# Start-up modulation slabs moved wholly onto TensorE: the chunk loop, its semaphore thresholds and the shared step counter

A Trainium2 kernel in raw Bass, reviewed for correctness before it was run.

## The reference

~~~python
import math
import jax, jax.numpy as jnp
from jax import lax
import numpy as np
D_MODEL = 2048
BATCH = 1
SEQ = 256
DEPTH = 2
HEAD_DIM = 128
N_ATTN_HEADS = D_MODEL // (2 * HEAD_DIM)
N_CONV_GROUPS = D_MODEL // (2 * HEAD_DIM)
D_ATTN = N_ATTN_HEADS * HEAD_DIM
D_CONV = N_CONV_GROUPS * HEAD_DIM
D_MIX = D_ATTN + D_CONV
D_IN = 3 * D_ATTN + 3 * D_CONV
SPLIT_POINTS = (D_ATTN, 2 * D_ATTN, 3 * D_ATTN, 3 * D_ATTN + D_CONV, 3 * D_ATTN + 2 * D_CONV)
D_FF = 4 * D_MODEL
CONV_WIDTH = 3
DILATED_CONFIGS = ((128, 1), (512, 4), (2048, 16))
BAND_BLOCK = 128
ROPE_THETA = 10000.0
DEEPNORM_ALPHA = (2 * DEPTH) ** 0.25
DEEPNORM_BETA = (8 * DEPTH) ** -0.25
MOD_SCALE = 0.1
LN_EPS = 1e-5
RMS_EPS = 1e-6
NEG_INF = -1e30
kernel_name = "hymba_dilated_attn_shortconv_deepnorm_adaln"
def _layer_norm(x, g, b):
    xf = x.astype(jnp.float32)
    mu = jnp.mean(xf, axis=-1, keepdims=True)
    var = jnp.mean(jnp.square(xf - mu), axis=-1, keepdims=True)
    y = (xf - mu) * lax.rsqrt(var + LN_EPS) * g.astype(jnp.float32) + b.astype(jnp.float32)
    return y.astype(x.dtype)
def _group_rms_norm(x, g):
    b, s, d = x.shape
    xf = x.astype(jnp.float32).reshape(b, s, d // HEAD_DIM, HEAD_DIM)
    xf = xf * lax.rsqrt(jnp.mean(jnp.square(xf), axis=-1, keepdims=True) + RMS_EPS)
    return (xf.reshape(b, s, d) * g.astype(jnp.float32)).astype(x.dtype)
def _rotary(t):
    s, dh = t.shape[2], t.shape[3]
    inv_freq = ROPE_THETA ** (-jnp.arange(0, dh, 2, dtype=jnp.float32) / dh)
    ang = jnp.arange(s, dtype=jnp.float32)[:, None] * inv_freq[None, :]
    cos = jnp.concatenate([jnp.cos(ang), jnp.cos(ang)], axis=-1)
    sin = jnp.concatenate([jnp.sin(ang), jnp.sin(ang)], axis=-1)
    tf = t.astype(jnp.float32)
    t1, t2 = jnp.split(tf, 2, axis=-1)
    rot = jnp.concatenate([-t2, t1], axis=-1)
    return (tf * cos + rot * sin).astype(t.dtype)
def _dilated_branch(q, k, v, window, dilation):
    b, h, s, dh = q.shape
    span = window // dilation
    seg = s // dilation
    nblk = -(-seg // BAND_BLOCK)
    pad = nblk * BAND_BLOCK - seg
    def to_blocks(t):
        t = t.reshape(b, h, seg, dilation, dh).transpose(0, 1, 3, 2, 4)
        t = jnp.pad(t, ((0, 0), (0, 0), (0, 0), (0, pad), (0, 0)))
        return t.reshape(b, h, dilation, nblk, BAND_BLOCK, dh)
    def with_prev(t):
        prev = jnp.pad(t[:, :, :, :-1], ((0, 0), (0, 0), (0, 0), (1, 0), (0, 0), (0, 0)))
        return jnp.concatenate([prev, t], axis=4)
    qb = to_blocks(q)
    kk = with_prev(to_blocks(k))
    vv = with_prev(to_blocks(v))
    scores = jnp.einsum('bhrnqd,bhrnkd->bhrnqk', qb, kk,
                        preferred_element_type=jnp.float32) * (dh ** -0.5)
    qi = jnp.arange(BAND_BLOCK)[:, None]
    kj = jnp.arange(2 * BAND_BLOCK)[None, :]
    dist = BAND_BLOCK + qi - kj
    band = (dist >= 0) & (dist <= span)
    has_prev = (jnp.arange(nblk)[:, None, None] > 0) | (kj[None] >= BAND_BLOCK)
    valid = band[None] & has_prev
    scores = jnp.where(valid, scores, NEG_INF)
    lse = jax.nn.logsumexp(scores, axis=-1)
    probs = jnp.exp(scores - lse[..., None])
    out = jnp.einsum('bhrnqk,bhrnkd->bhrnqd', probs, vv.astype(jnp.float32))
    out = out.reshape(b, h, dilation, nblk * BAND_BLOCK, dh)[:, :, :, :seg]
    out = out.transpose(0, 1, 3, 2, 4).reshape(b, h, s, dh)
    lse = lse.reshape(b, h, dilation, nblk * BAND_BLOCK)[..., :seg]
    lse = lse.transpose(0, 1, 3, 2).reshape(b, h, s)
    return out, lse
def _dilated_mixture(q, k, v):
    outs, lses = [], []
    for window, dilation in DILATED_CONFIGS:
        o, l = _dilated_branch(q, k, v, window, dilation)
        outs.append(o)
        lses.append(l)
    weights = jax.nn.softmax(jnp.stack(lses, axis=0), axis=0)
    return jnp.sum(weights[..., None] * jnp.stack(outs, axis=0), axis=0)
def _causal_short_conv(h, w):
    s = h.shape[1]
    hp = jnp.pad(h, ((0, 0), (CONV_WIDTH - 1, 0), (0, 0)))
    return sum(w[i] * hp[:, i:i + s] for i in range(CONV_WIDTH))
def setup_inputs(seed: int = 0) -> dict:
    key = jax.random.key(seed)
    ks = jax.random.split(key, 16)
    f32 = jnp.float32
    col_scale = jnp.ones((D_IN,), f32).at[2 * D_ATTN:3 * D_ATTN].set(DEEPNORM_BETA)
    return {
        "x": jax.random.normal(ks[0], (BATCH, SEQ, D_MODEL), f32),
        "c": jax.random.normal(ks[1], (BATCH, D_MODEL), f32),
        "w_in": jax.random.normal(ks[2], (DEPTH, D_MODEL, D_IN), f32) * (D_MODEL ** -0.5) * col_scale,
        "conv_w": jax.random.normal(ks[3], (DEPTH, CONV_WIDTH, D_CONV), f32) * (CONV_WIDTH ** -0.5),
        "mix_norm_g": 1.0 + 0.02 * jax.random.normal(ks[4], (DEPTH, D_MIX), f32),
        "w_out": jax.random.normal(ks[5], (DEPTH, D_MIX, D_MODEL), f32) * (D_MIX ** -0.5) * DEEPNORM_BETA,
        "w_mod": jax.random.normal(ks[6], (DEPTH, D_MODEL, 6 * D_MODEL), f32) * (D_MODEL ** -0.5) * MOD_SCALE,
        "b_mod": 0.01 * jax.random.normal(ks[7], (DEPTH, 6 * D_MODEL), f32),
        "ln1_g": 1.0 + 0.02 * jax.random.normal(ks[8], (DEPTH, D_MODEL), f32),
        "ln1_b": 0.01 * jax.random.normal(ks[9], (DEPTH, D_MODEL), f32),
        "w_ff1": jax.random.normal(ks[10], (DEPTH, D_MODEL, D_FF), f32) * (D_MODEL ** -0.5) * DEEPNORM_BETA,
        "w_ff2": jax.random.normal(ks[11], (DEPTH, D_FF, D_MODEL), f32) * (D_FF ** -0.5) * DEEPNORM_BETA,
        "ln2_g": 1.0 + 0.02 * jax.random.normal(ks[12], (DEPTH, D_MODEL), f32),
        "ln2_b": 0.01 * jax.random.normal(ks[13], (DEPTH, D_MODEL), f32),
    }
def reference(x, c, w_in, conv_w, mix_norm_g, w_out, w_mod, b_mod,
              ln1_g, ln1_b, w_ff1, w_ff2, ln2_g, ln2_b):
    b, s, _ = x.shape
    cond = jax.nn.silu(c)
    def heads(t):
        return t.reshape(b, s, N_ATTN_HEADS, HEAD_DIM).transpose(0, 2, 1, 3)
    for l in range(DEPTH):
        mod = cond @ w_mod[l] + b_mod[l]
        sh1, sc1, g1, sh2, sc2, g2 = jnp.split(mod[:, None, :], 6, axis=-1)
        u = x * (1.0 + sc1) + sh1
        proj = u @ w_in[l]
        q, k, v, gate_b, gate_c, h_in = jnp.split(proj, SPLIT_POINTS, axis=-1)
        attn = _dilated_mixture(_rotary(heads(q)), _rotary(heads(k)), heads(v))
        attn = attn.transpose(0, 2, 1, 3).reshape(b, s, D_ATTN).astype(x.dtype)
        conv = gate_b * _causal_short_conv(gate_c * h_in, conv_w[l])
        mixed = _group_rms_norm(jnp.concatenate([attn, conv], axis=-1), mix_norm_g[l])
        x = _layer_norm(DEEPNORM_ALPHA * x + (1.0 + g1) * (mixed @ w_out[l]), ln1_g[l], ln1_b[l])
        u = x * (1.0 + sc2) + sh2
        ff = jnp.square(jax.nn.relu(u @ w_ff1[l])) @ w_ff2[l]
        x = _layer_norm(DEEPNORM_ALPHA * x + (1.0 + g2) * ff, ln2_g[l], ln2_b[l])
    return x
_drawn_inputs = setup_inputs
def setup_inputs(seed=0):
    import zlib
    import numpy as np
    out = dict(_drawn_inputs(seed))
    spreads = {}
    factors = {'mix_norm_g': 5.493, 'ln1_b': 3.199, 'ln2_b': 3.284}
    for name, (base, spread) in spreads.items():
        noise = np.random.default_rng([zlib.crc32(name.encode()), seed]).standard_normal(out[name].shape)
        drawn = base * np.exp(spread * noise) if base else spread * noise
        out[name] = __import__('jax').numpy.asarray(drawn.astype(out[name].dtype))
    for name, factor in factors.items():
        out[name] = (out[name] * factor).astype(out[name].dtype)
    return out
~~~

## The kernel before

This version passed the check below.

Parts that the change does not touch are left out, as marked.

~~~python
from contextlib import ExitStack
import numpy as np
import concourse.bass as bass
from concourse import mybir
F32 = mybir.dt.float32
F32R = mybir.dt.float32r
ALU = mybir.AluOpType
ACT = mybir.ActivationFunctionType
AX_X = mybir.AxisListType.X
P = 128
D = 2048
SEQ = 256
T = SEQ // P
DEPTH = 2
HEADS = 8
FF = 4 * D
LN_EPS, RMS_EPS, NEG_INF = 1e-5, 1e-6, -1e30
ALPHA = float((2 * DEPTH) ** 0.25)
SCALE = float(P) ** -0.5
KC = D // P
GK = 2
GROUPS = KC // GK
NCOL = 512
GW = GK * NCOL
AHEAD = 4
RAW = 4
MODS = 4
U_IN = (6 * D // 2) // NCOL
U_OUT = D // NCOL
U_MIX = U_IN + U_OUT
BLOCKS = FF // D
U_LAYER = U_MIX + 2 * BLOCKS * (D // NCOL)
SLAB = 1024
SC = SLAB // P
SLABS = DEPTH * 6 * D // SLAB
START_SLABS = 2 * D // SLAB
MIX_SLABS = (6, 4)
FF_SLABS = (8, 2)
MIXER_AT = [8 * U_LAYER * layer for layer in range(DEPTH)]
FF_AT = [8 * (U_LAYER * layer + U_MIX) for layer in range(DEPTH)]
FF_UNITS = 8 * BLOCKS
# ... lines 42 to 54 left out
MOD_AT = mod_positions()
SPLITS = 56
HID_J = 2
QK_END = [[(19, 21), (31, 39)], [(7, 15), (31, 39)]]
Q_AT = [[22, 34], [10, 34]]
K_AT = [[25, 42], [18, 42]]
HEAD_AT = [[[27 + 2 * h for h in range(4)], [44 + 2 * h for h in range(4)]],
           [[20 + 2 * h for h in range(4)], [44 + 2 * h for h in range(4)]]]
O_AT = [[43, 59], [35, 59]]
Z_AT = [66, 90]
B_AT = [72, 96]
SSQ_AT = [74, 98]
R_AT = [76, 100]
TAKEN = set()
# ... lines 69 to 73 left out
GATE_SLABS = {12 * layer + 6 * part + 4 + half: (2 * layer + part, half)
              for layer in range(DEPTH) for part in range(2) for half in range(2)}
RED_NOT_BEFORE = {16: MIXER_AT[1] + 8, 17: MIXER_AT[1] + 12}
def red_positions():
    out = {}
    for i in range(SLABS - START_SLABS):
        n = START_SLABS + i
        p = max(MOD_AT[KC * (i + 1) - 1] + 2, RED_NOT_BEFORE.get(n, 0))
        while p in TAKEN or p in out:
            p += 1
        out[p] = n
    return out
RED_AT = red_positions()
NORM_ORDER = [(0, 0), (0, 1), (1, 0), (1, 1), (0, 2), (1, 2), (0, 3), (1, 3)]
EARLY = GROUPS - AHEAD
START_UNITS = 3
START_SHARE = START_SLABS * KC // 2
START_LABELS = GK * START_UNITS
START_LAST = START_LABELS * START_SLABS - START_LABELS - 1
def start_order(p):
    q, i = divmod(p, START_LABELS)
    return i // GK, GK * q + i % GK
def transpose_jobs():
    at, n = {}, 0
    def add(name, count):
        nonlocal n
        at[name] = n
        n += count
    for layer in range(DEPTH):
        modded = layer < DEPTH - 1
        if layer:
            add(("fill", 2 * layer), 8)
# ... lines 106 to 123 left out
def build(nc, x, cond_c, ln_cols, w_in, w_out, w_ff1, w_ff2, w_mod, b_mod, b_rows, conv_w, mix_g, ln1_g, ln1_b,
          ln2_g, ln2_b, cos, sin, mask, ident, out):
    JOB = transpose_jobs()
    ctx = ExitStack()
    with ctx:
        def sb(name, shape, dt=F32):
            return ctx.enter_context(nc.sbuf_tensor(name, shape, dt))
        def sem(name):
            return ctx.enter_context(nc.semaphore(name))
# ... lines 133 to 141 left out
        mod_raw = sb("mod_raw", [P, MODS, SLAB])
        mod_acc = sb("mod_acc", [P, 2, SLAB])
        utmp = sb("utmp", [P, 2, 2 * SEQ])
        Z = sb("Z", [P, 8200])
# ... lines 146 to 149 left out
        S = Z[:, 0:768].rearrange("p (s n) -> p s n", s=2)
        PT = Z[:, 768:1536].rearrange("p (s n) -> p s n", s=2)
        rtmp = Z[:, 1536:2048]
        A = Z[:, 2048:3072].rearrange("p (t n) -> p t n", t=T)
        B = Z[:, 3072:4096].rearrange("p (t n) -> p t n", t=T)
        V = Z[:, 4096:5120].rearrange("p (t n) -> p t n", t=T)
        KT = Z[:, 5120:6144].rearrange("p (h n) -> p h n", h=4)
        Y = KT
        ZT = Z[:, 6144:7176].rearrange("p (h n) -> p h n", h=4)
        QT = Z[:, 6144:7168].rearrange("p (h n) -> p h n", h=4)
        O = Z[:, 7176:8200].rearrange("p (t n) -> p t n", t=T)
        idn = sb("idn", [P, P])
        cs = sb("cs", [P, T, 64])
        sn = sb("sn", [P, T, 64])
        nsn = sb("nsn", [P, T, 64])
        msk = sb("msk", [P, 3 * P])
        ones = sb("ones", [P, 2])
        zero = sb("zero", [P, 1])
        junk = sb("junk", [P, T, P])
        mod_col = sb("mod_col", [P, SLABS * SC])
        mod_b = sb("mod_b", [P, SLABS * SC])
        mixg = sb("mixg", [P, DEPTH * KC])
        cw = sb("cw", [P, DEPTH * 3 * 8])
# ... lines 173 to 190 left out
        banks = [ctx.enter_context(nc.psum_tensor(f"bank{i}", [P, NCOL], F32)) for i in range(8)]
        pacc = [banks[0:2], banks[2:4]]
        tb = banks[4:6]
        sbank, obank = banks[6], banks[7]
        c_in = sem("c_in")
        first_in = sem("first_in")
        small_in = sem("small_in")
        chunk_used = sem("chunk_used")
        sum_done = sem("sum_done")
        sum_read = sem("sum_read")
        turn_done = sem("turn_done")
        turn_read = sem("turn_read")
        x_in = [sem(f"x_in{q}") for q in range(START_SLABS)]
        raw_in = [sem(f"raw_in{j}") for j in range(RAW)]
        start_in = [sem(f"start_in{j}") for j in range(8)]
# ... lines 206 to 210 left out
        pair_used = sem("pair_used")
        mod_used = sem("mod_used")
        cond_exp = sem("cond_exp")
        cond_ready = sem("cond_ready")
# ... lines 215 to 259 left out
            return fill // 2 * SPLITS + fill % 2 * 16 + n
        def wait_job(eng, n):
            eng.wait_ge(t_done, n + 1)
        @block.sync
        def _(sp):
            sp.dma_start(cc_in[:], cond_c).then_inc(c_in, 16)
            sp.dma_start(idn[:], ident).then_inc(first_in, 16)
            sp.dma_start(mod_b[:], b_mod).then_inc(first_in, 16)
            def load_x(q):
                sl = slice(q * NCOL, (q + 1) * NCOL)
                sp.dma_start(xt[:, :, sl], x.rearrange("(t p) n -> p t n", p=P)[:, :, sl]).then_inc(x_in[q], 16)
            load_x(0)
            small = [(cs[:], cos), (sn[:], sin), (msk[:], mask), (mixg[:], mix_g), (cw[:], conv_w), (lnc[:], ln_cols)]
            for dst, src in small:
                sp.dma_start(dst, src).then_inc(small_in, 16)
            sp.wait_ge(mod_used, 4)
            def load(weights, row, unit, j, free=True):
                slot = j % RAW
                if free:
                    sp.wait_ge(lo_ready, 8 * unit + (j - RAW + 1))
                sp.dma_start(raw[:, slot:slot + 1, :],
                             weights[bass.ds(row, 1), :, :].rearrange("a p n -> p a n")).then_inc(raw_in[slot], 16)
            for layer in range(DEPTH):
                base = U_LAYER * layer
                if layer == 0:
                    for j in range(GROUPS):
                        load(w_in, j, 0, j, free=j >= RAW)
                        if j in (3, 5, 7):
                            load_x(j // 2)
                first = 1 if layer == 0 else 0
                with sp.Fori(first, U_IN) as u:
                    for j in range(GROUPS):
                        load(w_in, (u + layer * U_IN) * GROUPS + j, u + base, j)
                with sp.Fori(0, U_OUT) as u:
                    for j in range(GROUPS):
                        load(w_out, (u + layer * U_OUT) * GROUPS + j, u + (base + U_IN), j)
                with sp.Fori(0, BLOCKS) as b:
                    for half, weights in enumerate((w_ff1, w_ff2)):
                        for u in range(4):
                            for j in range(GROUPS):
                                load(weights, (b * 4 + (layer * 4 * BLOCKS + u)) * GROUPS + j,
                                     b * 8 + (base + U_MIX + 4 * half + u), j)
            for i in range(4 * T):
                t, s = divmod(i, 4)
                sp.wait_ge(x_ready, 4 * (2 * DEPTH - 1) + i + 1)
                sl = slice(s * NCOL, (s + 1) * NCOL)
                sp.dma_start(out[t * P:(t + 1) * P, sl], xt[:, t, sl]).then_inc(stored, 16)
            sp.wait_ge(stored, 16 * 4 * T)
        @block.gpsimd
        def _(pool):
            def chunk(row):
                return w_mod[bass.ds(row, 1), :, :].rearrange("a p n -> p a n")
            for k in range(8):
                pool.dma_start(start_raw[:, k:k + 1, :], chunk(k)).then_inc(start_in[k], 16)
            with pool.Fori(1, 2 * START_SLABS) as r:
                for k in range(8):
                    if k % 2:
                        pool.wait_ge(chunk_used, 4 * r + ((k - 1) // 2 - 3))
                    else:
                        pool.wait_ge(mod_used, 4 * r + (k // 2 - 3))
                    pool.dma_start(start_raw[:, k:k + 1, :], chunk(r * 8 + k)).then_inc(start_in[k], 16)
            first = START_SLABS * KC
            for k in range(MODS):
                pool.dma_start(mod_raw[:, k:k + 1, :], chunk(first + k)).then_inc(mod_in[k], 16)
            def normalise(fill):
                for t in range(T):
                    pool.wait_ge(norm_ready, 2 * (fill - 1) + t + 1)
                    for s in (2, 3):
                        sl = xt[:, t, s * NCOL:(s + 1) * NCOL]
                        nc.gpsimd.tensor_scalar(sl, sl, rst[:, t:t + 1], nmu[:, t:t + 1], ALU.mult,
                                                ALU.add).then_inc(xhat_pool, 1)
            ends, q = [], 0
            for count in (MIX_SLABS[0], FF_SLABS[0], MIX_SLABS[1]):
                q += count * KC
                ends.append(q // MODS + 1)
            ends.append((SLABS - START_SLABS) * KC // MODS)
            start = 1
            for i, end in enumerate(ends):
                with pool.Fori(start, end) as r:
                    for k in range(MODS):
                        pool.wait_ge(mod_used, MODS * r + (START_SHARE + k - MODS + 1))
                        pool.dma_start(mod_raw[:, k:k + 1, :], chunk(r * MODS + (first + k))).then_inc(mod_in[k], 16)
                if i < 3:
                    normalise(i + 1)
                start = end
        @block.scalar
        def _(act):
            step = [0]
            def sync(ins):
                ins.then_inc(act_step, 1)
                step[0] += 1
                act.wait_ge(act_step, step[0])
            def prepare(unit, j, first=False):
                act.wait_ge(raw_in[j % RAW], unit * (16 * GROUPS // RAW) + 16 * (j // RAW + 1))
                if not first:
# ... lines 355 to 358 left out
            def split(n, slot, job, bank, dst, chunk, affine=None):
                wait_job(act, job)
                if affine is None:
                    act.wait_ge(split_ready, n - 1)
                    nc.scalar.activation(utmp[:, slot, :], tb[bank][:], ACT.Copy).then_inc(t_read[bank], 1)
                else:
                    if not (isinstance(n, int) and n < 2):
                        act.wait_ge(split_ready, n - 1)
                    for c in range(2):
                        scale, bias = affine(chunk + c)
                        ins = nc.scalar.activation(utmp[:, slot, c * SEQ:(c + 1) * SEQ],
                                                   tb[bank][:, c * SEQ:(c + 1) * SEQ], ACT.Identity,
                                                   bias=bias, scale=scale)
                    ins.then_inc(t_read[bank], 1)
# ... lines 373 to 375 left out
            def start_job(i):
# ... lines 377 to 379 left out
                for c in range(2):
                    k = 2 * i + c
                    ins = nc.scalar.activation(utmp[:, i % 2, c * SEQ:(c + 1) * SEQ], tb[0][:, c * SEQ:(c + 1) * SEQ],
                                               ACT.Identity, bias=u_shift[:, k:k + 1], scale=u_scale[:, k:k + 1])
                ins.then_inc(turn_read, 1)
                act.wait_ge(turn_read, i + 1)
                nc.scalar.activation(u_hi[:, 2 * i:2 * i + 2, :], utmp[:, i % 2, :], ACT.Copy).then_inc(split_hi, 1)
            def fill_job(fill, i):
# ... lines 388 to 391 left out
                for c in range(4):
                    k = 4 * s + c
                    ins = nc.scalar.activation(utmp[:, n % 2, c * P:(c + 1) * P], tb[job % 2][:, c * P:(c + 1) * P],
                                               ACT.Identity, bias=u_shift[:, k:k + 1], scale=u_scale[:, k:k + 1])
                ins.then_inc(t_read[job % 2], 1)
# ... lines 397 to 607 left out
        def _(dve):
# ... lines 609 to 617 left out
            def ahead(unit, j):
                prepare(unit + (j + AHEAD) // GROUPS, (j + AHEAD) % GROUPS)
            def mod_step(n, k, par, src, arrived, count):
                dve.wait_ge(arrived, count[1])
                a = mod_acc[:, par, :]
                if k == 0:
                    ins = nc.vector.tensor_scalar(a, src, cond[:, 0:1], None, ALU.mult)
                else:
                    dve.wait_ge(mod_used, count[0])
                    ins = nc.vector.scalar_tensor_tensor(out=a, in0=src, scalar=cond[:, k:k + 1], in1=a,
                                                         op0=ALU.mult, op1=ALU.add)
                ins.then_inc(mod_used, 1)
            def mod_next(q):
                first = START_SHARE
# ... lines 632 to 745 left out
                ahead(unit, EARLY + 1)
                fill_low(fill, 1)
                ahead(unit, EARLY + 2)
                normalise(fill, 1, 1)
                ahead(unit, EARLY + 3)
                fill_low(fill, 2)
                fill_low(fill, 3)
            def first_unit(fill, unit, side):
                for j in range(GROUPS):
                    ahead(unit, j)
                    if j < 4:
                        fill_low(fill, 4 + j)
                    else:
                        gain(fill, j - 4)
                    side(j)
            def start_mod(n, i):
                k = 2 * i
                q = n * KC + k
                mod_step(n, k, n % 2, start_raw[:, q % 8, :], start_in[q % 8], (q // 2, 16 * (q // 8 + 1)))
            def start_scale(q):
                dve.wait_ge(sum_done, q + 1)
                cols = slice(q * SC, (q + 1) * SC)
                nc.vector.tensor_tensor(mod_col[:, cols], tb[1][:, 0:SC], mod_b[:, cols], ALU.add).then_inc(sum_read, 1)
                dve.wait_ge(sum_read, q + 1)
                sh, sl = slice(q * SC, q * SC + 4), slice(4 * q, 4 * q + 4)
                nc.vector.tensor_copy(u_shift[:, sl], mod_col[:, sh])
                nc.vector.tensor_scalar(u_scale[:, sl], mod_col[:, q * SC + 4:(q + 1) * SC], 1.0, None,
                                        ALU.add).then_inc(start_ready, 1)
            def start_quarter(q):
                def some(i):
                    if q + 1 < START_SLABS:
                        start_mod(q + 1, i)
                    else:
                        mod_next(2 * i)
                        mod_next(2 * i + 1)
                start_scale(q)
                some(0)
                start_low(2 * q)
                some(1)
                start_low(2 * q + 1)
            def residual(unit, par, s, alpha):
                dve.wait_ge(pair_used, 8 * unit + 8)
                sl = slice(s * NCOL, (s + 1) * NCOL)
                for t in range(T):
                    pr = pacc[par][t]
                    ins = nc.vector.tensor_tensor(pr[:], pr[:], gate[:, sl], ALU.mult)
                sync(ins)
                for t in range(T):
# ... lines 794 to 800 left out
            def mixer(layer):
                base = U_LAYER * layer
                def side(u, j):
                    p = 8 * u + j
                    if not (layer == 0 and p == START_LAST):
                        mods(MIXER_AT[layer] + p)
                    slab_done(MIXER_AT[layer] + p)
                    for g in range(2):
# ... lines 809 to 844 left out
                        if p == B_AT[g]:
                            for i in range(2):
                                job = JOB[("b", layer, g)] + i
                                wait_job(dve, job)
                                nc.vector.tensor_tensor(Y[:, 2 * i:2 * i + 2, :],
                                                        tb[job % 2][:].rearrange("p (c n) -> p c n", c=2),
                                                        Y[:, 2 * i:2 * i + 2, :], ALU.mult).then_inc(t_read[job % 2], 1)
                        if p == SSQ_AT[g]:
# ... lines 853 to 856 left out
                        if p == R_AT[g]:
                            for i in range(2):
                                job = JOB[("r", layer, g)] + i
                                wait_job(dve, job)
                                for c in range(2):
                                    col = KC * layer + 8 + 4 * g + 2 * i + c
                                    yc = Y[:, 2 * i + c, :]
                                    ins = nc.vector.scalar_tensor_tensor(
                                        out=yc, in0=tb[job % 2][:, c * SEQ:(c + 1) * SEQ],
                                        scalar=mixg[:, col:col + 1], in1=yc, op0=ALU.mult, op1=ALU.mult)
                                ins.then_inc(t_read[job % 2], 1)
# ... lines 868 to 870 left out
                    if p == 8 * U_IN:
                        for i in range(2):
                            job = JOB[("red", 12 * layer + 5)] + i
                            dve.wait_ge(t_read[job % 2], job // 2 + 1)
                    if j == 7 and U_IN <= u < U_MIX - 1:
                        residual(base + u, u % 2, u - U_IN, ALPHA)
                def rotate(p, u):
                    dve.wait_ge(pair_used, 8 * base + p + 1)
                    if layer == 0 and u == 0:
                        dve.wait_ge(small_in, 16 * 6)
                        dve.wait_ge(cond_exp, 2)
                    start = layer == 0 and u < START_UNITS
                    banks = start_acc[u] if start else pacc[u % 2]
                    dst = B if start and u == 1 else A
                    for t in range(T):
                        ps = banks[t][:].rearrange("p (h a n) -> p h a n", h=4, a=2)
# ... lines 887 to 893 left out
                        ins = nc.vector.tensor_tensor(r[:, :, 1, :], ps[:, :, 0, :], rows(sn), ALU.mult)
                        if t == T - 1 and start and u == 0:
                            ins.then_inc(acc_read[1], 1)
                            dve.wait_ge(acc_read[1], 1)
                        elif t == T - 1 and not start:
                            ins.then_inc(acc_read[u % 2], 1)
                            dve.wait_ge(acc_read[u % 2], (base + u) // 2 + 1)
# ... lines 901 to 924 left out
                            if tap == 0:
                                ins = nc.vector.tensor_scalar(Y[:, c, :], src, w, None, ALU.mult)
                            else:
                                ins = nc.vector.scalar_tensor_tensor(out=Y[:, c, :], in0=src, scalar=w,
                                                                     in1=Y[:, c, :], op0=ALU.mult, op1=ALU.add)
                        sync(ins)
                for u in range(U_MIX):
                    if u == 0 and layer:
                        first_unit(2 * layer, base, lambda j: side(0, j))
                    elif u == U_MIX - 1:
                        last_unit(2 * layer + 1, base + u, ALPHA, lambda j: side(u, j))
                    else:
                        for j in range(GROUPS):
                            q, i = divmod(8 * u + j, START_LABELS)
                            if layer == 0 and q + 1 < START_SLABS:
                                start_mod(q + 1, 2 + i)
                                if i == START_LABELS - 1:
                                    start_quarter(q + 1)
                            ahead(base + u, j)
                            side(u, j)
            def mlp(layer):
                base = U_LAYER * layer + U_MIX
                final = layer == DEPTH - 1
                first_unit(2 * layer + 1, base, lambda j: None)
                for w in range(1, FF_UNITS):
                    block_no, s = divmod(w, 8)
                    def side(j):
                        mods(8 * (base + w) + j)
                        if 1 <= s <= 4 and j == HID_J:
                            for i in range(2):
                                n = SPLITS * layer + 24 + 8 * block_no + 2 * (s - 1) + i
                                split_low(n, utmp_pair(i), m_hi, m_lo, 4 * (s - 1) + 2 * i)
                        slab_done(8 * (base + w) + j)
                        if w in (FF_UNITS - 6, FF_UNITS - 5) and j == 5:
                            s0 = 2 * (w - (FF_UNITS - 6))
                            fold(layer, s0)
                            fold(layer, s0 + 1)
                    if w == FF_UNITS - 1 and not final:
                        last_unit(2 * layer + 2, base + w, 1.0, side)
                    else:
                        for j in range(EARLY if w == FF_UNITS - 1 else GROUPS):
                            ahead(base + w, j)
                            side(j)
                    if 4 <= s and w < FF_UNITS - 1:
                        par = (base + w) % 2
                        if block_no == BLOCKS - 1:
# ... lines 971 to 979 left out
            def fold(layer, s):
# ... lines 981 to 988 left out
                    ins = nc.vector.tensor_tensor(acc[:, t, sl], acc[:, t, sl], gate[:, sl], ALU.mult)
                sync(ins)
                for t in range(T):
                    ins = nc.vector.scalar_tensor_tensor(out=xt[:, t, sl], in0=xt[:, t, sl], scalar=ALPHA,
                                                         in1=acc[:, t, sl], op0=ALU.mult, op1=ALU.add)
                sync(ins)
            nc.vector.memset(ones[:], 1.0).then_inc(ones_ready, 1)
            nc.vector.memset(ve[:], 1.0).then_inc(ones_ready, 1)
            nc.vector.memset(zero[:], 0.0).then_inc(ones_ready, 1)
            dve.wait_ge(c_in, 16)
            dve.wait_ge(cond_exp, 1)
            sync(nc.vector.tensor_scalar(cc_e[:], cc_e[:], 1.0, None, ALU.add))
            sync(nc.vector.reciprocal(cc_e[:], cc_e[:]))
            nc.vector.tensor_tensor(cond[:], cc_in[:], cc_e[:], ALU.mult).then_inc(cond_ready, 1)
            dve.wait_ge(cond_ready, 1)
            for i in range(KC // 2):
                start_mod(0, i)
            dve.wait_ge(first_in, 16 * 2)
            prepare(0, 0)
            prepare(0, 1)
            start_quarter(0)
            prepare(0, 2)
            prepare(0, 3)
            for layer in range(DEPTH):
                mixer(layer)
                mlp(layer)
            fill, unit = 2 * DEPTH, DEPTH * U_LAYER - 1
            last_tile(fill, unit, 1.0, 0)
            last_root(fill, 0)
            gain(fill, 0, (0,))
            last_tile(fill, unit, 1.0, 1)
            gain(fill, 1, (0,))
# ... lines 1021 to 1023 left out
            for s in range(4):
                gain(fill, s, (1,))
        @block.tensor
        def _(pe):
            def begin_job(job):
                if job >= 2:
                    pe.wait_ge(t_read[job % 2], job // 2)
                return tb[job % 2]
            def group(label, slot, k0, acc_pair, hi, lo):
                pe.wait_ge(lo_ready, label + 1)
                for kk in range(GK):
# ... lines 1035 to 1037 left out
                    for t in range(T):
                        o = acc_pair[t][:]
                        tok = slice(t * P, (t + 1) * P)
                        nc.tensor.matmul(o, hi[:, k, tok], wh, start=(k == 0), stop=False)
                        nc.tensor.matmul(o, lo[:, k, tok], wh, start=False, stop=False)
                        ins = nc.tensor.matmul(o, hi[:, k, tok], wl, start=False, stop=(k == KC - 1))
                ins.then_inc(pair_used, 1)
            def half(label, slot, k0, o, t, hi, lo):
                pe.wait_ge(lo_ready, label + 1)
                for kk in range(GK):
# ... lines 1048 to 1050 left out
                    tok = slice(t * P, (t + 1) * P)
                    nc.tensor.matmul(o[:], hi[:, k, tok], wh, start=(k == 0), stop=False)
                    nc.tensor.matmul(o[:], lo[:, k, tok], wh, start=False, stop=False)
                    ins = nc.tensor.matmul(o[:], hi[:, k, tok], wl, start=False, stop=(k == KC - 1))
                return ins
            def last_unit(unit, hi, lo, side):
# ... lines 1057 to 1089 left out
            def unit_groups(unit, hi, lo, operand=None, side=None):
                par = unit % 2
                for j in range(GROUPS):
                    if j == 0 and unit >= 2:
                        pe.wait_ge(acc_read[par], unit // 2)
                    if operand is not None:
# ... lines 1096 to 1099 left out
            def reduce_slab(par, job, steps):
                b = begin_job(job)
                pe.wait_ge(mod_used, steps)
                for c in range(SC):
                    ins = nc.tensor.matmul(b[:, c:c + 1], mod_acc[:, par, c * P:(c + 1) * P], ones[:, 0:1],
                                           start=True, stop=True)
                ins.then_inc(t_done, 1)
            def gate_slab(par, job0, steps):
                for i in range(2):
                    b = begin_job(job0 + i)
                    pe.wait_ge(mod_used, steps)
                    nc.tensor.matmul(b[:], ones[:, 0:1].to_broadcast([P, P]), mod_acc[:, par, i * NCOL:(i + 1) * NCOL],
                                     start=True, stop=True).then_inc(t_done, 1)
            def slab_sum(p):
                n = RED_AT.get(p)
                if n in GATE_SLABS:
                    gate_slab(n % 2, JOB[("red", n)], (n + 1) * KC - START_SHARE)
                elif n is not None:
                    reduce_slab(n % 2, JOB[("red", n)], (n + 1) * KC - START_SHARE)
            def turn(job, src):
                b = begin_job(job)
                for c in range(2):
                    for t in range(T):
                        ins = nc.tensor.transpose(b[:, c * SEQ + t * P:c * SEQ + (t + 1) * P], src(c, t), idn[:])
                ins.then_inc(t_done, 1)
            def start_chunk(n, i):
                k = 2 * i + 1
                q = n * KC + k
                if n == 0 and i == 0:
                    pe.wait_ge(cond_ready, 1)
                if n and i == 0:
                    pe.wait_ge(sum_read, n)
                pe.wait_ge(start_in[q % 8], 16 * (q // 8 + 1))
                for c in range(SC):
                    ins = nc.tensor.matmul(tb[1][:, c:c + 1], start_raw[:, q % 8, c * P:(c + 1) * P], cond[:, k:k + 1],
                                           start=(i == 0 and c == 0), stop=False)
                ins.then_inc(chunk_used, 1)
            def start_sum(n):
                pe.wait_ge(mod_used, KC // 2 * (n + 1))
                for c in range(SC):
                    ins = nc.tensor.matmul(tb[1][:, c:c + 1], mod_acc[:, n % 2, c * P:(c + 1) * P], ones[:, 0:1],
                                           start=False, stop=(c == SC - 1))
                ins.then_inc(sum_done, 1)
            def start_turn(i):
                if i:
                    pe.wait_ge(turn_read, i)
                for c in range(2):
                    for t in range(T):
                        ins = nc.tensor.transpose(tb[0][:, c * SEQ + t * P:c * SEQ + (t + 1) * P],
                                                  xt[:, t, (2 * i + c) * P:(2 * i + c + 1) * P], idn[:])
                ins.then_inc(turn_done, 1)
            def start_fill(q):
                pe.wait_ge(x_in[q], 16)
                start_turn(2 * q)
                start_sum(q)
                start_turn(2 * q + 1)
            def start_units(side):
                for i in range(KC // 2):
                    start_chunk(0, i)
                start_fill(0)
                for p in range(START_SLABS * START_LABELS):
                    unit, j = start_order(p)
                    pe.wait_ge(split_ready, j + 1)
                    group(p, p % AHEAD, GK * j, start_acc[unit], u_hi, u_lo)
                    side(p // 8, p % 8)
                    q, i = divmod(p, START_LABELS)
                    if q + 1 < START_SLABS and i < START_LABELS - 2:
                        start_chunk(q + 1, 2 * i)
                        start_chunk(q + 1, 2 * i + 1)
                    if q + 1 < START_SLABS and i == START_LABELS - 2:
                        start_fill(q + 1)
                pe.wait_ge(turn_read, 2 * START_SLABS)
                pe.wait_ge(sum_read, START_SLABS)
            def turn_tile(fill, i):
                t, s = NORM_ORDER[i]
                wait_xhat(pe, fill, t, s)
                b = begin_job(JOB[("fill", fill)] + i)
                for c in range(4):
                    k = 4 * s + c
                    ins = nc.tensor.transpose(b[:, c * P:(c + 1) * P], xt[:, t, k * P:(k + 1) * P], idn[:])
                ins.then_inc(t_done, 1)
            def mixer(layer):
                base = U_LAYER * layer
                def side(u, j):
                    p = 8 * u + j
                    slab_sum(MIXER_AT[layer] + p)
                    for g in range(2):
# ... lines 1187 to 1193 left out
                        for h in range(4):
                            head = 8 * layer + 4 * g + h
                            start = HEAD_AT[layer][g][h]
                            if p == start:
# ... lines 1198 to 1201 left out
                                if head:
                                    pe.wait_ge(s_read, head)
                                nc.tensor.matmul(sbank[:, 0:P], QT[:, h, 0:P], KT[:, h, 0:P], start=True, stop=True)
                                nc.tensor.matmul(sbank[:, P:3 * P], QT[:, h, P:2 * P], KT[:, h, 0:2 * P],
                                                 start=True, stop=True).then_inc(s_done, 1)
                            if p == start + 3:
                                pe.wait_ge(exp_ready, head + 1)
                                b = begin_job(JOB[("p", layer, 4 * g + h)])
                                for i in range(3):
                                    ins = nc.tensor.transpose(b[:, i * P:(i + 1) * P],
                                                              S[:, h % 2, i * P:(i + 1) * P], idn[:])
                                ins.then_inc(t_done, 1)
                            if p == start + 5:
# ... lines 1215 to 1219 left out
                                if head:
                                    pe.wait_ge(o_read, head)
                                if layer and head == 8 * layer:
                                    pe.wait_ge(rms_ready, 2 * layer)
                                col = slice(h * P, (h + 1) * P)
                                nc.tensor.matmul(obank[:, 0:P], PT[:, h % 2, 0:P], V[:, 0, col], start=True, stop=True)
                                nc.tensor.matmul(obank[:, P:2 * P], PT[:, h % 2, P:2 * P], V[:, 0, col],
                                                 start=True, stop=False)
                                nc.tensor.matmul(obank[:, P:2 * P], PT[:, h % 2, 2 * P:3 * P], V[:, 1, col],
                                                 start=False, stop=True).then_inc(o_done, 1)
                        if p == O_AT[layer][g]:
                            pe.wait_ge(o_ready, 2 * layer + g + 1)
# ... lines 1232 to 1246 left out
                        if p == SSQ_AT[g]:
# ... lines 1248 to 1252 left out
                            for t in range(T):
                                for c in range(4):
                                    ins = nc.tensor.matmul(obank[:, 4 * t + c:4 * t + c + 1],
                                                           ZT[:, c, 2 + t * P:2 + (t + 1) * P], ones[:, 0:1],
                                                           start=True, stop=True)
                            ins.then_inc(o_done, 1)
                        if p == R_AT[g]:
                            pe.wait_ge(rms_ready, 2 * layer + g + 1)
                            for i in range(2):
                                b = begin_job(JOB[("r", layer, g)] + i)
                                for c in range(2):
                                    for t in range(T):
                                        idx = 4 * t + 2 * i + c
                                        ins = nc.tensor.matmul(b[:, c * SEQ + t * P:c * SEQ + (t + 1) * P],
                                                               rst[:, idx:idx + 1].to_broadcast([P, P]), idn[:],
                                                               start=True, stop=True)
# ... lines 1269 to 1320 left out
def kernel(x, c, w_in, conv_w, mix_norm_g, w_out, w_mod, b_mod, ln1_g, ln1_b, w_ff1, w_ff2, ln2_g, ln2_b):
# ... lines 1322 to 1354 left out
    for name, a in arrays.items():
        a = np.ascontiguousarray(a)
        feed[f"{name}_dram"] = a
        args.append(nc.dram_tensor(f"{name}_dram", a.shape, mybir.dt.from_np(a.dtype), kind="ExternalInput").ap())
    args.append(nc.dram_tensor("out_dram", (SEQ, D), F32, kind="ExternalOutput").ap())
# ... lines 1360 to 1363 left out
~~~

## The change

The first four modulation slabs were computed half by VectorE, into `mod_acc`, and half by TensorE, straight into `tb[1]`. The change gives all sixteen chunks of each start slab to TensorE, so VectorE is free to prepare weights and u during start-up. `chunk_used` becomes the only release signal for `start_raw`. A small closing matmul raises `sum_done`, and `START_SHARE` becomes zero because VectorE takes no start-up step any more.

~~~diff
--- before.py
+++ after.py
@@ -86,9 +86,9 @@
 RED_AT = red_positions()
 NORM_ORDER = [(0, 0), (0, 1), (1, 0), (1, 1), (0, 2), (1, 2), (0, 3), (1, 3)]
 EARLY = GROUPS - AHEAD
 START_UNITS = 3
-START_SHARE = START_SLABS * KC // 2
+START_SHARE = 0
 START_LABELS = GK * START_UNITS
 START_LAST = START_LABELS * START_SLABS - START_LABELS - 1
 def start_order(p):
     q, i = divmod(p, START_LABELS)
@@ -271,9 +271,9 @@
             load_x(0)
             small = [(cs[:], cos), (sn[:], sin), (msk[:], mask), (mixg[:], mix_g), (cw[:], conv_w), (lnc[:], ln_cols)]
             for dst, src in small:
                 sp.dma_start(dst, src).then_inc(small_in, 16)
-            sp.wait_ge(mod_used, 4)
+            sp.wait_ge(chunk_used, 8)
             def load(weights, row, unit, j, free=True):
                 slot = j % RAW
                 if free:
                     sp.wait_ge(lo_ready, 8 * unit + (j - RAW + 1))
@@ -312,12 +312,9 @@
             for k in range(8):
                 pool.dma_start(start_raw[:, k:k + 1, :], chunk(k)).then_inc(start_in[k], 16)
             with pool.Fori(1, 2 * START_SLABS) as r:
                 for k in range(8):
-                    if k % 2:
-                        pool.wait_ge(chunk_used, 4 * r + ((k - 1) // 2 - 3))
-                    else:
-                        pool.wait_ge(mod_used, 4 * r + (k // 2 - 3))
+                    pool.wait_ge(chunk_used, 8 * r + (k - 7))
                     pool.dma_start(start_raw[:, k:k + 1, :], chunk(r * 8 + k)).then_inc(start_in[k], 16)
             first = START_SLABS * KC
             for k in range(MODS):
                 pool.dma_start(mod_raw[:, k:k + 1, :], chunk(first + k)).then_inc(mod_in[k], 16)
@@ -757,12 +754,8 @@
                         fill_low(fill, 4 + j)
                     else:
                         gain(fill, j - 4)
                     side(j)
-            def start_mod(n, i):
-                k = 2 * i
-                q = n * KC + k
-                mod_step(n, k, n % 2, start_raw[:, q % 8, :], start_in[q % 8], (q // 2, 16 * (q // 8 + 1)))
             def start_scale(q):
                 dve.wait_ge(sum_done, q + 1)
                 cols = slice(q * SC, (q + 1) * SC)
                 nc.vector.tensor_tensor(mod_col[:, cols], tb[1][:, 0:SC], mod_b[:, cols], ALU.add).then_inc(sum_read, 1)
@@ -772,11 +765,9 @@
                 nc.vector.tensor_scalar(u_scale[:, sl], mod_col[:, q * SC + 4:(q + 1) * SC], 1.0, None,
                                         ALU.add).then_inc(start_ready, 1)
             def start_quarter(q):
                 def some(i):
-                    if q + 1 < START_SLABS:
-                        start_mod(q + 1, i)
-                    else:
+                    if q + 1 == START_SLABS:
                         mod_next(2 * i)
                         mod_next(2 * i + 1)
                 start_scale(q)
                 some(0)
@@ -936,9 +927,8 @@
                     else:
                         for j in range(GROUPS):
                             q, i = divmod(8 * u + j, START_LABELS)
                             if layer == 0 and q + 1 < START_SLABS:
-                                start_mod(q + 1, 2 + i)
                                 if i == START_LABELS - 1:
                                     start_quarter(q + 1)
                             ahead(base + u, j)
                             side(u, j)
@@ -1000,10 +990,8 @@
             sync(nc.vector.tensor_scalar(cc_e[:], cc_e[:], 1.0, None, ALU.add))
             sync(nc.vector.reciprocal(cc_e[:], cc_e[:]))
             nc.vector.tensor_tensor(cond[:], cc_in[:], cc_e[:], ALU.mult).then_inc(cond_ready, 1)
             dve.wait_ge(cond_ready, 1)
-            for i in range(KC // 2):
-                start_mod(0, i)
             dve.wait_ge(first_in, 16 * 2)
             prepare(0, 0)
             prepare(0, 1)
             start_quarter(0)
@@ -1121,26 +1109,21 @@
                 for c in range(2):
                     for t in range(T):
                         ins = nc.tensor.transpose(b[:, c * SEQ + t * P:c * SEQ + (t + 1) * P], src(c, t), idn[:])
                 ins.then_inc(t_done, 1)
-            def start_chunk(n, i):
-                k = 2 * i + 1
+            def start_chunk(n, k):
                 q = n * KC + k
-                if n == 0 and i == 0:
+                if n == 0 and k == 0:
                     pe.wait_ge(cond_ready, 1)
-                if n and i == 0:
+                if n and k == 0:
                     pe.wait_ge(sum_read, n)
                 pe.wait_ge(start_in[q % 8], 16 * (q // 8 + 1))
                 for c in range(SC):
                     ins = nc.tensor.matmul(tb[1][:, c:c + 1], start_raw[:, q % 8, c * P:(c + 1) * P], cond[:, k:k + 1],
-                                           start=(i == 0 and c == 0), stop=False)
+                                           start=(k == 0 and c == 0), stop=(k == KC - 1 and c == SC - 1))
                 ins.then_inc(chunk_used, 1)
-            def start_sum(n):
-                pe.wait_ge(mod_used, KC // 2 * (n + 1))
-                for c in range(SC):
-                    ins = nc.tensor.matmul(tb[1][:, c:c + 1], mod_acc[:, n % 2, c * P:(c + 1) * P], ones[:, 0:1],
-                                           start=False, stop=(c == SC - 1))
-                ins.then_inc(sum_done, 1)
+                if k == KC - 1:
+                    nc.tensor.matmul(tb[1][:, SC:SC + 1], idn[:], ones[:, 0:1], start=True, stop=True).then_inc(sum_done, 1)
             def start_turn(i):
                 if i:
                     pe.wait_ge(turn_read, i)
                 for c in range(2):
@@ -1150,23 +1133,22 @@
                 ins.then_inc(turn_done, 1)
             def start_fill(q):
                 pe.wait_ge(x_in[q], 16)
                 start_turn(2 * q)
-                start_sum(q)
                 start_turn(2 * q + 1)
             def start_units(side):
-                for i in range(KC // 2):
-                    start_chunk(0, i)
+                for k in range(KC):
+                    start_chunk(0, k)
                 start_fill(0)
                 for p in range(START_SLABS * START_LABELS):
                     unit, j = start_order(p)
                     pe.wait_ge(split_ready, j + 1)
                     group(p, p % AHEAD, GK * j, start_acc[unit], u_hi, u_lo)
                     side(p // 8, p % 8)
                     q, i = divmod(p, START_LABELS)
                     if q + 1 < START_SLABS and i < START_LABELS - 2:
-                        start_chunk(q + 1, 2 * i)
-                        start_chunk(q + 1, 2 * i + 1)
+                        for k in range(4 * i, 4 * i + 4):
+                            start_chunk(q + 1, k)
                     if q + 1 < START_SLABS and i == START_LABELS - 2:
                         start_fill(q + 1)
                 pe.wait_ge(turn_read, 2 * START_SLABS)
                 pe.wait_ge(sum_read, START_SLABS)
~~~

## The check

The check is the build for the chip, then a run in the instruction-level simulator with its race detector on. The run must end, and the outputs must be finite and agree with the reference within bounds. The ways it can end:

A. it passes
B. a data race: two accesses to the same memory (SBUF, PSUM or DRAM) that nothing orders, a PSUM bank conflict among them
C. a semaphore race: a wait that different increments can meet, or an increment or clear that is not ordered with a wait and can change what the wait sees
D. deadlock or hang: instructions wait on each other for ever, whether the build finds the cycle, the simulator stops, or the run times out
E. NaN or inf turns up in an output or on the way
F. wrong values: finite, but they differ from the reference by more than the check allows
G. a read of memory that was never written or still holds another tile's data, or an access out of bounds
H. the build refuses the kernel: no space, an operand or instruction that the hardware rules do not allow, or a check of the builder such as low-precision accumulation
I. the chip stops the program with an error

## The review, before the run

**Step counter `mod_used` (least trusted).** Only `mod_step` increments it in the code shown. VectorE used to add START_SLABS * KC // 2 = 32 for the start slabs, and now it adds none. Every consumer therefore has to be rebased.

- Pool refill: `MODS * r + (START_SHARE + k - MODS + 1)`. With 0 this is the count of ring steps up to the previous user of the slot. Correct.
- `mod_next`: `first = START_SHARE` is the base for ring steps, and 0 is the right base. The rest of the function is not shown.
- `slab_sum`: `(n + 1) * KC - START_SHARE`, not touched by the change. Here the subtracted number means the chunks that VectorE did not do.

The two meanings agreed before only because the split was half and half: 64 - 32 = 32. For n = 4 the old wait was 80 - 32 = 48, which is 32 start steps plus 16 ring steps. VectorE now does none of the 64 start chunks, so the right threshold is (n + 1) * 16 - 64 = 16. The code asks for 80.

**Can 80 be reached later?** 80 ring steps means the end of slab 8. TensorE is in order and stops at the `pe.wait_ge(mod_used, steps)` of slab 4, in `reduce_slab` or `gate_slab`. With TensorE stopped, `pair_used` and `t_done` stop too.

VectorE runs only AHEAD = 4 weight groups in front. It also stops on `pair_used` in `rotate`, and `slab_done` consumes the slab's sum. Its `mods` calls are interleaved with those waits, so it cannot supply 64 more steps.

Even with unlimited lead the wait cannot be met for the last slabs. Slab n = 23 asks for 24 * 16 = 384, while the whole run makes (24 - 4) * 16 = 320 increments. TensorE stays blocked, the stores wait for `x_ready`, and the run does not end.

**`start_raw` ring.** Pool waits for `8 * r + (k - 7)`. The previous user of slot k is chunk 8(r-1)+k, whose completion makes `chunk_used` exactly that number. Trips 1 to 7 plus the prologue load 64 chunks, and TensorE uses 64. Safe.

**Chunk schedule.** `start_chunk(0, k)` covers 0..15. For later slabs i = 0..3 gives `range(4 * i, 4 * i + 4)`, again 0..15, before `start_fill` at i = 4. Safe.

**`tb[1]`.** The sixteen chunks accumulate in columns 0..7, with start only at k = 0, c = 0. The closing matmul writes column 8 with `start=True`. By the Trainium skill's PSUM page this clears written bits over the bank but not data, so the finished sums stay readable. Nothing accumulates on them afterwards. `sum_done` follows the earlier matmuls in order, and the next slab waits for `sum_read` n before overwriting. Safe.

**`idn` and `ones`.** The closing matmul reads `idn` before the `x_in[0]` wait. The old `start_turn(0)` also had no visible `first_in` wait, so an earlier wait in the hidden TensorE prologue is likely. `ones` is written before `cond_ready`, the same VectorE order that `mod_used` gave before. Small doubt.

**SP gate.** `sp.wait_ge(chunk_used, 8)` needs the first eight chunks, `cond_ready` and `start_in`. No weight loaded after it is needed for them, so there is no cycle.

**VectorE start.** `start_scale(q)` waits `sum_done` q + 1, raised once per slab. Quarter q + 1 is consumed at label i = 5, while TensorE finishes that sum after i = 3, with groups already prepared. No cycle there.

**`mod_acc`.** The start slabs no longer write it. Slab 4 begins at k = 0 with a plain `tensor_scalar` write, so there is no stale read.

**Numerics and build.** The same products are summed in fp32 in a different order. Shapes and dtypes match forms already used in `reduce_slab`. No concern.

The start-up phase itself holds together. The first reduction of a ring slab does not.

A 2%, B 2%, C 1%, D 92%, E 0.5%, F 1%, G 1%, H 0.4%, I 0.1%.

Forecast: D.

## The result

The version deadlocked.

~~~text
DeadlockException: Deadlock detected!
simulate(): machine quiescent with 18 timeline(s) still parked — deadlock:
  core 0 I-10197: parked on DeviceAcquire { device: Engine { engine: PE, component: WAIT_STAGE }, role: OTHER, parts: DeviceParts { mask: 65535, mode: 0 } }
  core 0 I-10197: parked on SemWait { wait: SyncWait { sync_type: semaphore, id: 136, ant_name: Some("mod_used"), wait_mode: sem_ge_imm, wait_value: Some(80), wait_reg: None }, receive_overhead_ns: 29 }
  core 0 I-10199: parked on DeviceAcquire { device: Engine { engine: PE, component: WAIT_STAGE }, role: OTHER, parts: DeviceParts { mask: 65535, mode: 0 } }
  core 0 I-1911: parked on SemWait { wait: SyncWait { sync_type: semaphore, id: 135, ant_name: Some("pair_used"), wait_mode: sem_ge_imm, wait_value: Some(35), wait_reg: None }, receive_overhead_ns: 8 }
  core 0 I-1913: parked on DeviceAcquire { device: Engine { engine: Activation, component: WAIT_STAGE }, role: OTHER, parts: DeviceParts { mask: 65535, mode: 0 } }
  core 0 I-21131: parked on SemWait { wait: SyncWait { sync_type: semaphore, id: 134, ant_name: Some("lo_ready"), wait_mode: sem_ge_reg, wait_value: None, wait_reg: Some("SP_tmp_103") }, receive_overhead_ns: 0 }
  core 0 I-21256: parked on SemWait { wait: SyncWait { sync_type: semaphore, id: 136, ant_name: Some("mod_used"), wait_mode: sem_ge_reg, wait_value: None, wait_reg: Some("Pool_tmp_1533") }, receive_overhead_ns: 8 }
  core 0 I-5416: parked on SemWait { wait: SyncWait { sync_type: semaphore, id: 142, ant_name: Some("t_done"), wait_mode: sem_ge_imm, wait_value: Some(7), wait_reg: None }, receive_overhead_ns: 7 }
  core 0 I-5418: parked on DeviceAcquire { device: Engine { engine: DVE, component: WAIT_STAGE }, role: OTHER, parts: DeviceParts { mask: 65535, mode: 0 } }
  core 0 I-5420: parked on DeviceAcquire { device: Engine { engine: DVE, component: WAIT_STAGE }, role: OTHER, parts: DeviceParts { mask: 65535, mode: 0 } }
  core 0 I-5422: parked on DeviceAcquire { device: Engine { engine: DVE, component: WAIT_STAGE }, role: OTHER, parts: DeviceParts { mask: 65535, mode: 0 } }
  core 0 I-5424: parked on DeviceAcquire { device: Engine { engine: DVE, component: WAIT_STAGE }, role: OTHER, parts: DeviceParts { mask: 65535, mode: 0 } }
  core 0 I-5425: parked on DeviceAcquire { device: Engine { engine: DVE, component: WAIT_STAGE }, role: OTHER, parts: DeviceParts { mask: 65535, mode: 0 } }
  core 0 I-5427: parked on DeviceAcquire { device: Engine { engine: DVE, component: WAIT_STAGE }, role: OTHER, parts: DeviceParts { mask: 65535, mode: 0 } }
[cut]
~~~

## The repair

A later version passed the same check. Against the failing version:

~~~diff
--- before.py
+++ after.py
@@ -1095,21 +1095,21 @@
             def gate_slab(par, job0, steps):
                 for i in range(2):
                     b = begin_job(job0 + i)
                     pe.wait_ge(mod_used, steps)
                     nc.tensor.matmul(b[:], ones[:, 0:1].to_broadcast([P, P]), mod_acc[:, par, i * NCOL:(i + 1) * NCOL],
                                      start=True, stop=True).then_inc(t_done, 1)
             def slab_sum(p):
                 n = RED_AT.get(p)
                 if n in GATE_SLABS:
-                    gate_slab(n % 2, JOB[("red", n)], (n + 1) * KC - START_SHARE)
+                    gate_slab(n % 2, JOB[("red", n)], (n + 1 - START_SLABS) * KC + START_SHARE)
                 elif n is not None:
-                    reduce_slab(n % 2, JOB[("red", n)], (n + 1) * KC - START_SHARE)
+                    reduce_slab(n % 2, JOB[("red", n)], (n + 1 - START_SLABS) * KC + START_SHARE)
             def turn(job, src):
                 b = begin_job(job)
                 for c in range(2):
                     for t in range(T):
                         ins = nc.tensor.transpose(b[:, c * SEQ + t * P:c * SEQ + (t + 1) * P], src(c, t), idn[:])
                 ins.then_inc(t_done, 1)
             def start_chunk(n, k):
                 q = n * KC + k
                 if n == 0 and k == 0:
~~~

## Why

**The fault.** The change sets `START_SHARE = 0` but keeps the old threshold in `slab_sum`: `(n + 1) * KC - START_SHARE`. That value goes to `pe.wait_ge(mod_used, steps)` in `gate_slab` and `reduce_slab`.

`mod_used` counts VectorE's `mod_step` calls. `START_SLABS` is 4 and `KC` is 16, so the start slabs hold 64 chunks.

- Before the change VectorE did half of them. At the end of slab n the counter stood at 32 + (n - 3) * 16, and `(n + 1) * 16 - 32` is the same number.
- After the change VectorE does none. The counter then stands at (n - 3) * 16, while the code asks for (n + 1) * 16. Every threshold is 64 too high.

In the old formula the subtracted `START_SHARE` stood for the chunks that TensorE had taken. Its name and its other uses mean the steps that VectorE took. Only an even split makes the two equal.

**How the message arises.** The first ring slab is n = 4, and `GATE_SLABS` contains 4, so the call is `gate_slab`. It asks for 5 * 16 = 80 where 16 would be right. The PE instruction in the report is parked on `mod_used` with `wait_value: Some(80)`. In `slab_sum`, only n = 4 gives 80.

In TensorE's code the wait for 80 stands before the matmul with `.then_inc(t_done, 1)` and before all later weight groups, which raise `pair_used`. In VectorE's code `rotate` waits on `pair_used`, and `wait_job` waits on `t_done`. The counter stayed below 80, so the missing `mod_step` calls stand behind the wait at which VectorE is parked.

The report shows `t_done` awaited at 7, next to parked DVE entries. So TensorE waits for VectorE's later steps, and VectorE waits for a job that stands at or behind TensorE's blocked wait.

The other entries fit as followers:
- `pair_used` at 35, beside an Activation entry.
- `lo_ready` on an SP register.
- `mod_used` on a Pool register, which is the ring refill waiting for more steps.

No amount of lead would save the run. Slab 23 asks for 384, while the ring holds (24 - 4) * 16 = 320 steps in all.

**The repair.** Both changed lines use `(n + 1 - START_SLABS) * KC + START_SHARE`. This is the number of ring steps through slab n plus whatever VectorE did at start-up. It gives 16 for n = 4 and 320 for n = 23. With the old share of 32 it would give 48 for n = 4, as before.

The `gate_slab` line lowers the wait that was reported from 80 to 16. The `reduce_slab` line is needed as well: n = 6 asked for 112 instead of 48, and n = 21 for 352 when the ring holds 320 steps. This is a cure, because the wait still requires all sixteen steps of the slab being read.

The repair leaves the rest of the change as it was, and the repaired version passed. So the new `start_chunk` loop, the closing matmul on `tb[1]`, the `chunk_used` gates on Pool and SP, and the start-up without `start_mod` needed no repair.

**Not settled.** The value `mod_used` had reached is not printed, nor are the register thresholds of Pool and SP. The bodies of `slab_done` and `mods` and the full job numbering are left out. So which VectorE line holds the wait for 7, and which job that is, cannot be counted out. Repairing only one of the two lines was not run.

## On a chip

Yes: the wait for 80 cannot be met on the chip either, so the kernel would hang there until the runtime's timeout. This rests on the simulator's report for the wait for 80, on the arithmetic of the code (384 asked, 320 ever made) and on the Trainium skill's page on debugging hangs, which names unsatisfiable semaphore waits as a usual cause; no chip run is shown.

## The review in hindsight

The forecast was right in letter and place. The deciding step was to go through the consumers of `mod_used`, including lines the diff does not touch, and to put n = 4 into `slab_sum`: "the right threshold is (n + 1) * 16 - 64 = 16. The code asks for 80." The tool printed 80. The check of slab 23, 384 wanted against 320 ever made, closed the case without following VectorE's hidden waits.

Two steps were looser. The review wrote that TensorE stops "in `reduce_slab` or `gate_slab`", although `GATE_SLABS` evaluates to a dict with 4 among its keys and settles it as `gate_slab`. It also said that "`slab_done` consumes the slab's sum" and that VectorE "cannot supply 64 more steps". The body of `slab_done` is left out, so that part was an inference. The count for slab 23 did not depend on it.

## What to carry to other kernels

When work moves from one engine to another, recompute every wait on the counter that the work used to raise, above all in lines the diff leaves alone. A constant for an even split can stand for one engine's share in one formula and the other's in the next, and the two agree only at half. Put the first and the last trip into each threshold and compare the last with the total number of increments the whole run makes.
